# A change to a kernel

A Trainium2 kernel in raw Bass. Each change is traced through the code before it is run; then its result is given, and at the end why.

## The inputs

From the reference program:

~~~python
D_MODEL = 1024
BATCH = 1
SEQ = 512
DEPTH = 1
GRID_W = 64
CTX_LEN = 256
N_MIXERS = 4
D_FF = 4 * D_MODEL
N_MOD = 6
EPS = 1e-6
CONV_W = 3
HG_HEAD_DIM = 128
HG_HEADS = D_MODEL // HG_HEAD_DIM
HG_CHUNK = 32
S5_GROUP = 16
S5_GROUPS = D_MODEL // S5_GROUP
S5_STATE = 64
S5_DT_MIN = 1e-3
S5_DT_MAX = 1e-1
NA_HEADS = 16
NA_HEAD_DIM = D_MODEL // NA_HEADS
NA_ROWS = 8
NA_COLS = 16
NA_STRIP = 2 * NA_COLS
DEPTH_2 = 2
N_ATTN_HEADS = 8
HEAD_DIM = D_MODEL // 16
ATTN_DIM = N_ATTN_HEADS * HEAD_DIM
Q_BLOCK = 128
FORGET_BIAS_MEAN = 3.0
POOL_WINDOWS = (2, 4, 8, 16)
N_POOL_GROUPS = len(POOL_WINDOWS)
POOL_GROUP_DIM = D_MODEL // 8
POOL_DIM = N_POOL_GROUPS * POOL_GROUP_DIM
EVEN_IN_DIM = 3 * ATTN_DIM + N_ATTN_HEADS + POOL_DIM
EVEN_MIX_DIM = ATTN_DIM + POOL_DIM
CONV_DIM = D_MODEL
CONV_WIDTH = 31
D_FF_2 = 2816
FFN_CONV_WIDTH = 3
N_EVEN = (DEPTH_2 + 1) // 2
N_ODD = DEPTH_2 // 2
_drawn_inputs = setup_inputs
def setup_inputs(seed=0):
    out = dict(first_inputs(seed))
    for name, value in second_inputs(seed + 1).items():
        if name != "x":
            out[name + "_2"] = value
    return out
def setup_inputs(seed=0):
    import zlib
    import numpy as np
    out = dict(_drawn_inputs(seed))
    spreads = {}
    factors = {'norm_gains': 3.136,
     'even_q_norm_g_2': 6.268,
     'even_k_norm_g_2': 4.957,
     'odd_dw_b_2': 3.386,
     'odd_ln_b_2': 6.951,
     'ffn_conv_b_2': 3.341,
     'odd_norm_g_2': 3.405,
     'odd_ln_g_2': 3.218}
    for name, (base, spread) in spreads.items():
        noise = np.random.default_rng([zlib.crc32(name.encode()), seed]).standard_normal(out[name].shape)
        drawn = base * np.exp(spread * noise) if base else spread * noise
        out[name] = jnp.asarray(drawn.astype(out[name].dtype))
    for name, factor in factors.items():
        out[name] = (out[name] * factor).astype(out[name].dtype)
    return out
~~~

## The kernel

This version passes the check below. Parts that the changes do not touch are left out, as marked.

~~~python
from contextlib import ExitStack
import concourse.bass as bass
from concourse import mybir
F32 = mybir.dt.float32
F32R = mybir.dt.float32r
ALU = mybir.AluOpType
ACT = mybir.ActivationFunctionType
AX = mybir.AxisListType
ds = bass.ds
P = 128
T = 512
TB = T // P
D = 1024
DC = D // P
# ... lines 15 to 17 left out
HEADS, DH = 8, 64
WINDOWS = (2, 4, 8, 16)
WINDOW_STEPS = sum(w.bit_length() - 1 + w - 1 for w in WINDOWS)
TAPS = 31
PADU = TAPS - 1
TAPS_PE = (0, 3, 4, 4, 4, 5, 9, 10)
# ... lines 24 to 30 left out
UW = 256
# ... lines 32 to 34 left out
U_EVEN = U_MLP + 32
U_EOUT = U_EVEN + 8
U_PW1 = U_EOUT + 4 + 34
U_PW2 = U_PW1 + 8
# ... lines 39 to 41 left out
ROWS, TILE_ROWS = {}, []
# ... lines 43 to 54 left out
TILE_COL = [sum(TILE_ROWS[:t]) for t in range(VT)]
TURNED = ((0, 1), (1, 5), (5, VT))
S_EPS, S_BF, S_CS, S_MOD, S_DUMP = 0, 1, 2, 10, 58
S_MN, S_RS, S_RR = 112, 120, 128
S_GS0, S_MG0, S_GS1, S_MG1, S_Q8, S_RT, S_B1 = 66, 74, 82, 90, 98, 100, 104
S_2MG0 = S_GS0
ST_X0, ST_Y0, ST_X1, ST_Y1, ST_X2, ST_F0, ST_X3, ST_F1 = range(8)
# ... lines 62 to 70 left out
    return (FIRST, FIRST + 1, None)[u] if u < FIRST else u + 2
def scaled_tap(n, k):
# ... lines 73 to 78 stand in the diff
    return 9 * (stat - sum(other < stat for other in SUMMED_BY_PE)) - 2 * sum(other < stat for other in TWO_BY_PE)
def squares_before(stat):
    return 8 * (stat - (stat > ST_X1))
ROOT_LATE = (ST_X2, ST_F0, ST_F1)
EVEN_COLUMNS = (1544, 1800, 0, 512, 256, 768, 1024, 1280)
# ... lines 84 to 89 stand in the diff
        base = (nc.sbuf_base + 63) // 64 * 64
        def at(name, kib, shape, dt=F32):
            return nc.alloc_sbuf_tensor_at(name, shape, dt, offset=base + int(kib * 1024))
        def sem(name):
            return ctx.enter_context(nc.semaphore(name))
# ... lines 95 to 101 stand in the diff
        RAW_3 = at("RAW_3", 56, [P, 8, UW])
        WH_3 = at("WH_3", 64, [P, 8, UW], F32R)
        WL_3 = at("WL_3", 72, [P, 8, UW], F32R)
        CR = at("CR", 48, [97, HEADS, T])
        UP = at("UP", 64, [P, 4, 16 + T])
        PA = at("PA", 72.5, [P, 2, 16 + T])
        RAW = at("RAW", 80, [P, 2, 8, UW])
        WH = at("WH", 96, [P, 2, 8, UW], F32R)
        WL = at("WL", 112, [P, 2, 8, UW], F32R)
        Y = at("Y", 128, [P, DC, T])
        XROW = at("XROW", 128, [P, TB, D])
        ARAW_2 = at("ARAW_2", 128, [P, 2, 8, UW])
        QK = at("QK", 128, [P, 8, T])
        HHP = at("HHP", 128, [P, 8, T], F32R)
        UPAD = at("UPAD", 128, [P, DC, PADU + T])
        VCOL = at("VCOL", 145, [P, sum(TILE_ROWS)])
# ... lines 118 to 124 stand in the diff
        FH = at("FH", 176.5, [P, 8, P], F32R)
        FL = at("FL", 180.5, [P, 8, P], F32R)
        DG = at("DG", 172.5, [P, 2, max(TAPS_PE), P])
        PIVOT = at("PIVOT", 186.5, [P, T])
        CP = at("CP", 48, [P, 8, T])
# ... lines 130 to 139 stand in the diff
        CA = at("CA", 188.5, [8, 2, 256 + T])
        ZP = at("ZP", 196.5, [P, 2, 2 + T])
        R = at("R", 200.75, [P, T])
        SQ = at("SQ", 202.75, [P, T])
        IDENT = at("IDENT", 204.75, [P, P], F32R)
        ONES = at("ONES", 205.25, [P, P])
        BD = at("BD", 205.75, [P, P])
        MASK = at("MASK", 206.25, [P, P], F32R)
        small = at("small", 206.75, [P, 136])
        PS_ = ctx.enter_context(nc.psum_tensor("PSUM", [P, 8, T], F32))
        ST_BANK, COL_BANK = 4, 5
        TURN_BANKS, LAST_BANKS = (6, 7, 4, 5), (2, 3, 6, 7)
        TAP_BANKS, SUM_BANK, SQUARE_BANK = ((4, 5), (6, 7)), 4, 5
# ... lines 153 to 156 left out
        def sc_(k, n=1):
            return small[:, k:k + n]
# ... lines 159 to 164 left out
        s_x, s_h = sem("input_chunk_ready"), sem("hidden_chunk_ready")
# ... lines 166 to 179 left out
        sp_t, sp_y, sp_h = sem("split_scaled"), sem("split_shifted"), sem("split_hi")
        sp_g = sem("unscaled_split_hi")
        s_rt, s_rc, s_vr = sem("root_turned"), sem("root_columns"), sem("last_v_rows")
# ... lines 183 to 185 left out
        f_z, f_t, f_y, f_s, f_p, f_h = (sem("ffn_" + x) for x in ("z", "centre", "taps", "silu", "product", "hi"))
        s_fw, s_fh, s_fl, s_f = sem("forget_w"), sem("forget_w_hi"), sem("forget_w_lo"), sem("forget_logits")
        e_f, e_a, e_c, e_cr = sem("logit_biased"), sem("logit_act"), sem("cumsum_step"), sem("decay_rows")
# ... lines 189 to 198 stand in the diff
                                             ("scaled_taps", "scaled_taps_added", "chunk", "first_chunks_centred",
                                              "first_mean", "first_mean_copied", "minus_mean_weights"))
# ... lines 201 to 203 left out
        n_c, n_t, n_a, n_h = (sem("ln_" + x) for x in ("centred", "scaled", "silu", "hi"))
        s_zero = sem("pads_cleared")
# ... lines 206 to 216 left out
        def first_unit(u, i):
            k = slice(2 * i, 2 * i + 2)
# ... lines 219 to 224 stand in the diff
        def _(sp):
            def load(u, j, w, c0, k0=0, kn=8):
                if isinstance(u, int) and u < FIRST + 2:
                    sp.wait_ge(s_lo0, pieces(3, u - FIRST))
                else:
                    sp.wait_ge(s_lo, halves(u - 2, 2))
                sp.dma_start(RAW[:, j, 0:kn, :], w[:, k0:k0 + kn, ds(c0, UW)]).then_inc(s_raw[j], 16)
            def load_mod(a):
                if a == 9:
                    sp.wait_ge(s_ap, 3)
                else:
                    sp.wait_ge(s_ad, 3 if a == 8 else a - 5)
                sp.dma_start(ARAW[:, a % 2], ada[:, :, a * UW:a * UW + UW]).then_inc(s_ar[a % 2], 16)
            def load_first_mod(i, part):
                a = (4 + i, i)[part]
                if i == 1:
                    sp.wait_ge(s_xt, DC)
                elif i >= 2:
                    sp.wait_ge((s_ad, s_ap)[part], i - 1)
                dst, done = ((ARAW, s_ar), (ARAW_2, s_ar2))[i % 2]
                sp.dma_start(dst[:, part], ada[:, :, a * UW:a * UW + UW]).then_inc(done[part], 16)
# ... lines 246 to 253 left out
            def rows(name, ap, n):
                t, r = ROWS[name]
                sp.dma_start(VROW[r:r + n, t, :], ap).then_inc(s_vin if t else s_vin0, 16)
# ... lines 257 to 291 left out
            sp.dma_start(small[0:8, S_BF:S_BF + 1], i["even_b_f_2"].rearrange("a h -> h a")).then_inc(s_vin2, 16)
# ... lines 293 to 306 left out
            for g in range(4):
                if g == 3:
                    sp.wait_ge(s_ad, 20)
                    sp.dma_start(FRAW[:, :, :], ein[:, :, 1536:1536 + P]).then_inc(s_fw, 16)
                    sp.dma_start(WP[:, :, :], i["even_w_pool_2"][0].rearrange("g c d -> c g d")).then_inc(s_wp, 16)
                with sp.Fori(0, 2) as it:
                    for j in range(2):
                        load(it * 2 + (U_MLP + 8 * g + j), j, w_in, it * (2 * UW) + (g * D + j * UW))
                with sp.Fori(0, 2) as it:
                    for j in range(2):
# ... lines 317 to 333 stand in the diff
                for first, steps, kn in GROUPS:
                    with sp.Fori(0, steps) as it:
                        load(it * 2 + u, 0, up, it * UW + first * UW)
                        load(it * 2 + (u + 1), 1, up, it * UW + (F2 + first * UW))
                    u += 2 * steps
                    with sp.Fori(0, 2) as it:
                        for j in range(2):
                            load(it * 2 + (u + j), j, down, it * (2 * UW) + j * UW, 2 * first, kn)
# ... lines 342 to 345 left out
            for n in range(DC):
                sp.wait_ge(s_lo, halves(U_PW1 + n - 2, 2))
                sp.dma_start(RAW[:, n % 2, :, 0:P], pw1[:, :, 0, n * P:n * P + P]).then_inc(s_raw[n % 2], 16)
                sp.dma_start(RAW[:, n % 2, :, P:UW], pw1[:, :, 1, n * P:n * P + P]).then_inc(s_gate[n % 2], 16)
# ... lines 350 to 354 left out
            for n in range(3):
                sp.wait_ge(s_yc, 2 * n + 4)
                sp.dma_start(rows_out[:, :, n * UW:n * UW + UW], XROW[:, :, n * UW:n * UW + UW]).then_inc(s_out, 16)
            for b in range(TB):
                sp.wait_ge(s_ya, b + 1)
                sp.dma_start(out[0, b * P:b * P + P, 3 * UW:D], XROW[:, b, 3 * UW:D]).then_inc(s_out, 16)
            sp.wait_ge(s_out, 16 * (3 + TB))
        @block.gpsimd
        def _(pool):
# ... lines 364 to 371 left out
            for h in range(2):
                pool.wait_ge(s_const, 3 + h)
                pool.memset(BD[h * DH:h * DH + DH, h * DH:h * DH + DH], 1.0).then_inc(s_const, 1)
# ... lines 375 to 392 left out
            pool.memset(UP[:, :, 0:16], 0.0).then_inc(s_zero, 1)
# ... lines 394 to 406 left out
            for g, w in enumerate(WINDOWS):
                for t in range(w - 1):
                    pool.wait_ge(e_w, step)
# ... lines 410 to 415 stand in the diff
                for k in range(1, TAPS_ADD[n]):
                    before = added_tap(n, k)
# ... lines 418 to 446 left out
        def _(act):
# ... lines 448 to 474 left out
            def split_shift(m, gs, sh, chunks=range(DC)):
                for c in chunks:
                    act.wait_ge(sp_t, 8 * m + c + 1)
                    act.activation(TF[:, c % 2, :], TA[:, c % 2, :], ACT.Identity, scale=sc_(gs + c),
                                   bias=sc_(sh + c)).then_inc(sp_y, 1)
# ... lines 480 to 567 left out
            act.activation(FH[:, :, :], FRAW[:, :, :], ACT.Copy).then_inc(s_fh, 1)
# ... lines 569 to 584 left out
            act.activation(CA[:, 0, 0:T], CA[:, 0, 0:T], ACT.Exp, scale=-1.0).then_inc(e_a, 1)
            act.wait_ge(e_a, 2)
            act.activation(CA[:, 0, 0:T], CA[:, 0, 0:T], ACT.Ln, bias=ONES[0:8, 0:1]).then_inc(e_a, 1)
# ... lines 588 to 591 left out
            def tile_roots(m):
                for n in (m, m + 1):
                    act.wait_ge(s_hn, n + 1)
                    act.activation(SQT[:, QK_TILES[n], :], PS_[:, 6 + n % 2, :], ACT.Ln, bias=sc_(S_EPS), scale=1.0 / DH
                                   ).then_inc(e_ln, 1)
                for n in (m, m + 1):
                    act.wait_ge(e_ln, n + 1)
                    act.activation(SQT[:, QK_TILES[n], :], SQT[:, QK_TILES[n], :], ACT.Exp, scale=-0.5).then_inc(e_r, 1)
            for p in range(7):
                hi_half(U_EVEN + p + 2, p % 2, 0)
                hi_half(U_EVEN + p + 2, p % 2, 1)
                if 2 <= p < 6:
# ... lines 604 to 648 stand in the diff
                    hi_half(u + 2, 0, 0)
                    hi_half(u + 2, 0, 1)
# ... lines 651 to 656 left out
            for u in range(U_EOUT, U_EOUT + 4):
                out_window(ST_F0, u, 2 * (u - U_EOUT), "ffn_norm", 0)
            rms(ST_F0, 1.0 / D)
# ... lines 660 to 665 left out
            def feed_forward(layer, next_stat):
# ... lines 667 to 669 left out
                for first, steps, kn in GROUPS:
                    with act.Fori(0, steps) as it:
                        for j, half in ((0, 0), (1, NG)):
                            hi_half(it * 2 + (u + 2 + j), j, 0)
                            for c in range(2):
# ... lines 675 to 678 left out
                                act.activation(TA[:, c, :], ZP[:, c, 2:T + 2], ACT.Identity,
                                               scale=col(f"fw{layer}2", it * 2 + (half + 2 * first + c)),
                                               bias=col(f"fb{layer}", it * 2 + (half + 2 * first + c))).then_inc(f_t, 1)
# ... lines 682 to 725 left out
            def diagonals(n):
                if n >= 3:
                    act.wait_ge(g_m, n - 2)
                for k in range(TAPS_PE[n]):
                    act.activation(DG[:, n % 2, k, :], IDENT[:, :].bitcast(F32), ACT.Copy,
                                   scale=col("dw_w0", 8 * (TAPS - TAPS_PE[n] + k) + n)).then_inc(g_d, 1)
            act.preload_act_table_set(SIGMOID)
            for n in range(DC):
# ... lines 734 to 746 left out
                if n == 2:
                    act.wait_ge(g_n, 1)
                    act.activation(PIVOT[:, :], PS_[:, TAP_BANKS[0][0], :], ACT.Copy).then_inc(g_c, 1)
                act.wait_ge(g_u, n + 1)
                for k in range(TAPS_ADD[n]):
# ... lines 752 to 754 left out
                    act.activation(PRD[:, before % RING, :] if k else CP[:, n, :], UPAD[:, n, tap:tap + T], ACT.Copy,
                                   scale=col("dw_w0", 8 * tap + n)).then_inc(g_p, 1)
# ... lines 757 to 763 left out
                elif n == 5:
                    square_chunk(2)
                    square_chunk(3)
                elif n == 6:
# ... lines 768 to 771 left out
            act.activation(TF[:, 0, :], PS_[:, SUM_BANK, :], ACT.Square, scale=1.0 / D).then_inc(n_d, 1)
            act.wait_ge(n_v, 1)
            act.activation(R[:, :], R[:, :], ACT.Ln, bias=sc_(S_EPS)).then_inc(n_l, 1)
            act.wait_ge(n_l, 1)
            act.activation(R[:, :], R[:, :], ACT.Exp, scale=-0.5).then_inc(n_r, 1)
            act.preload_act_table_set(SILU)
# ... lines 778 to 784 stand in the diff
                act.activation(HH[:, c, :], TF[:, c % 2, :], ACT.Copy).then_inc(n_h, 1)
            act.preload_act_table_set(LN_EXP)
            for u in range(U_PW2, U_PW2 + 4):
                out_window(ST_F1, u, 2 * (u - U_PW2), "ffn_norm", 8)
            rms(ST_F1, 1.0 / D)
# ... lines 790 to 794 left out
        def _(dve):
            tt, stt = dve.tensor_tensor, dve.scalar_tensor_tensor
            def lo_half(u, j, half, kn=8):
                dve.wait_ge(s_hi, halves(u, half + 1))
                a, b = (0, 4) if half == 0 else (4, kn)
                tt(WL[:, j, a:b, :], RAW[:, j, a:b, :], WH[:, j, a:b, :].bitcast(F32), ALU.subtract).then_inc(s_lo, 1)
# ... lines 801 to 828 left out
            def split(m, gs=None, gain=None, k=0):
# ... lines 830 to 834 left out
                for c in range(DC):
                    dve.wait_ge(sp_h, 8 * m + c + 1)
                    if gain is None:
                        tt(XL[:, c, :], TF[:, c % 2, :], XH[:, c, :].bitcast(F32), ALU.subtract).then_inc(s_x, 1)
                    else:
                        stt(XL[:, c, :], TA[:, c % 2, :], col(gain, k + c), XH[:, c, :].bitcast(F32), ALU.mult,
# ... lines 841 to 847 stand in the diff
                stt(XL[:, c, :], X[:, c, :], col(gain, k + c), XH[:, c, :].bitcast(F32), ALU.mult, ALU.subtract
                    ).then_inc(s_x, 1)
# ... lines 850 to 860 left out
            def residual_window(u, j, n, stat=None, dst=X, first=False, prep=True, gain=None, k=0):
                dve.wait_ge(s_mm, u + 1)
                for c in range(2):
                    d = dst[:, ds(n + c, 1), :] if not isinstance(n, int) else dst[:, n + c:n + c + 1, :]
                    src = PS_[:, 2 * j + c:2 * j + c + 1, :]
                    ins = dve.tensor_copy(d, src) if first else tt(d, src, d, ALU.add)
                    if stat is not None:
                        ins.then_inc(s_xu, 1)
                    elif c == 1:
                        ins.then_inc(s_ev, 1)
# ... lines 871 to 1089 left out
            def log_decays():
                dve.wait_ge(e_a, 3)
                stt(TF[0:8, 1, :], CA[:, 1, 0:T], 0.0, CA[:, 0, 0:T], ALU.min, ALU.subtract).then_inc(e_c, 1)
# ... lines 1093 to 1101 left out
            def scaled_head(n):
                lo, hi, pair = n % 2 * DH, n % 2 * DH + DH, n // 2
                dve.wait_ge(e_r, 4 if pair < 2 else 8)
                if n >= 2:
                    dve.wait_ge(a_s, 4 * n - 4)
                stt(QS[0:DH, n % 2, :], QK[lo:hi, pair, :], small[lo:hi, S_Q8:S_Q8 + 1], SQT[lo:hi, pair, :],
                    ALU.mult, ALU.mult).then_inc(a_qk, 1)
                stt(KS[0:DH, n % 2, :], QK[lo:hi, pair + 4, :], col("k_g")[lo:hi, :], SQT[lo:hi, pair + 4, :],
                    ALU.mult, ALU.mult).then_inc(a_qk, 1)
            for p in range(8):
                u, j = U_EVEN + p, p % 2
                dve.wait_ge(s_mm, u + 1)
                if p < 2:
                    dve.wait_ge(s_zero, 1)
# ... lines 1116 to 1121 left out
                elif p < 6:
# ... lines 1123 to 1125 left out
                    dve.wait_ge(e_q, m + 2)
                    dve.tensor_copy(sc_(S_DUMP), sc_(S_EPS)).then_inc(s_ev, 1)
# ... lines 1128 to 1136 stand in the diff
                    lo_half(u + 2, j, 1)
                if p < 3:
                    running_sum(p)
                if p == 1:
                    dve.wait_ge(s_rt, 1)
                    dve.tensor_copy(sc_(S_RT, TB), PS_[:, ST_BANK, 0:TB]).then_inc(s_rc, 1)
                if p == 2:
                    dve.wait_ge(s_f, 1)
                    dve.memset(QS[64:97, :, :], 0.0).then_inc(s_zero, 1)
                    dve.memset(KS[64:97, :, :], 0.0).then_inc(s_zero, 1)
                    dve.wait_ge(s_zero, 3)
                    dve.memset(QS[96:97, :, :], 1.0)
                    dve.memset(KS[64:65, :, :], -1.0).then_inc(s_zero, 1)
                if p == 6:
                    dve.wait_ge(e_w, WINDOW_STEPS)
                    for g, w in enumerate(WINDOWS):
                        stt(UP[:, g, 16:], POOLED[g][:, :], 1.0 / w, UP[:, g, 16:], ALU.mult, ALU.subtract
# ... lines 1154 to 1173 stand in the diff
                    lo_half(U_EOUT + 1, 1, s // 10)
                if s % 4 == 0 and 12 <= s < 28:
                    g = s // 4 - 3
# ... lines 1177 to 1185 stand in the diff
            def feed_forward(layer, next_stat):
                u = U_FFN[layer]
                t0 = 4 * 11 * layer
                dve.memset(ZP[:, :, 0:2], 0.0)
                dve.wait_ge(s_r, (ST_F0, ST_F1)[layer] + 1)
                for first, steps, kn in GROUPS:
                    with dve.Fori(0, steps) as it:
                        for j, half in ((0, 0), (1, NG)):
# ... lines 1194 to 1218 left out
                            if j == 1:
                                for c in range(2):
                                    n = it * 2 + c
                                    dve.wait_ge(f_h, it * 2 + (t0 // 2 + 2 * first + c + 1))
                                    tt(HL[:, ds(n, 1), :], TF[:, c:c + 1, :], HH[:, ds(n, 1), :].bitcast(F32),
                                       ALU.subtract).then_inc(s_h, 1)
# ... lines 1225 to 1315 left out
        def _(pe):
            def product(u, j, mh, ml, kn=8, ready=None, base_=0, stat=None):
                pe.wait_ge(s_ev, u - 1)
                for k in range(kn):
                    if k == 0 or k == 4:
                        pe.wait_ge(s_lo, halves(u, k // 4 + 1))
                    pe.wait_ge(ready, base_ + k + 1)
                    if stat is not None and k == 5:
                        channel_sum(stat)
                    for c in range(2):
                        wh, wl = (w[:, j, k, c * P:c * P + P] for w in (WH, WL))
                        o = PS_[:, 2 * j + c, :]
                        pe.matmul(o, wh, mh[:, k, :], start=(k == 0), stop=False)
                        pe.matmul(o, wh, ml[:, k, :], start=False, stop=False)
                        mm = pe.matmul(o, wl, mh[:, k, :], start=False, stop=(k == kn - 1))
                mm.then_inc(s_mm, 1)
            def first_chunk(u, units, mh, ml, base_, s_hi_chunk, hi):
                pe.wait_ge(s_hi_chunk, hi)
                for j in units:
                    pe.wait_ge(s_lo, halves(u + j, 1))
                    for c in range(2):
                        wh, wl = (w[:, j, 0, c * P:c * P + P] for w in (WH, WL))
                        pe.matmul(PS_[:, 2 * j + c, :], wh, mh[:, 0, :], start=True, stop=False)
                        pe.matmul(PS_[:, 2 * j + c, :], wl, mh[:, 0, :], start=False, stop=False)
                pe.wait_ge(s_x, base_ + 1)
                for j in units:
                    for c in range(2):
                        pe.matmul(PS_[:, 2 * j + c, :], WH[:, j, 0, c * P:c * P + P], ml[:, 0, :], start=False, stop=False)
            def two_units(u, mh, ml, base_, s_hi_chunk, hi):
                pe.wait_ge(s_ev, u)
                first_chunk(u, (0, 1), mh, ml, base_, s_hi_chunk, hi)
                for first, last, units in ((1, 5, (0, 1)), (5, 8, (0,)), (5, 8, (1,))):
                    for k in range(first, last):
                        pe.wait_ge(s_x, base_ + k + 1)
                        for j in units:
                            if k == 4:
                                pe.wait_ge(s_lo, halves(u + j, 2))
                            for c in range(2):
                                wh, wl = (w[:, j, k, c * P:c * P + P] for w in (WH, WL))
                                o = PS_[:, 2 * j + c, :]
                                pe.matmul(o, wh, mh[:, k, :], start=False, stop=False)
                                pe.matmul(o, wh, ml[:, k, :], start=False, stop=False)
                                mm = pe.matmul(o, wl, mh[:, k, :], start=False, stop=(k == 7))
                    if last == 8:
                        mm.then_inc(s_mm, 1)
            def x_units(u0, n, base_):
                with pe.Fori(0, n // 2) as it:
                    for j in range(2):
                        product(it * 2 + (u0 + j), j, XH, XL, 8, s_x, base_)
# ... lines 1365 to 1405 left out
            def turn_vectors(nth):
                t0, t1 = TURNED[nth]
                for t in range(t0, t1):
                    n, at_ = TILE_ROWS[t], TILE_COL[t] - TILE_COL[t0]
                    tr = pe.transpose(PS_[:, COL_BANK, at_:at_ + n], VROW[0:n, t, :], IDENT[0:n, 0:n].bitcast(F32))
                tr.then_inc(s_vt, 1)
            def first_product(u, k):
                raw, hi, lo = first_unit(u, k // 2)
                mm = None
                for c in range(2):
# ... lines 1416 to 1419 left out
                    mm = pe.matmul(o, wl, XH[:, k, :], start=False, stop=(k == 7))
# ... lines 1421 to 1530 left out
            for k in range(8):
# ... lines 1532 to 1538 left out
                else:
# ... lines 1540 to 1544 left out
                    mm = pe.matmul(o, FL[:, k, :], XH[:, k, :], start=False, stop=(k == 7))
                    if k == 7:
                        mm.then_inc(s_f, 1)
                    for c in range(2):
# ... lines 1549 to 1552 left out
                        mm = pe.matmul(o, wl, XH[:, k, :], start=False, stop=(k == 7))
                    if k == 7:
                        mm.then_inc(s_mm, 1)
# ... lines 1556 to 1558 left out
            for b in range(TB):
                mm = pe.matmul(PS_[:, ST_BANK, b:b + 1], R[0:1, b * P:b * P + P], ONES[0:1, 0:1], start=True, stop=True)
            mm.then_inc(s_rt, 1)
# ... lines 1562 to 1571 left out
            for j in range(2):
# ... lines 1573 to 1575 left out
                for b in range(TB):
                    o = PS_[:, 2 * j + b // 2, b % 2 * UW:b % 2 * UW + UW]
                    for k in range(8):
                        xh, xl = (x[:, k, b * P:b * P + P] for x in (XH, XL))
                        pe.matmul(o, xh, WH[:, j, k, :], start=(k == 0), stop=False)
                        pe.matmul(o, xl, WH[:, j, k, :], start=False, stop=False)
                        mm = pe.matmul(o, xh, WL[:, j, k, :], start=False, stop=(k == 7))
                mm.then_inc(s_mm, 1)
                if j == 0:
                    head_sums(6)
            pe.wait_ge(s_zero, 4)
            pe.wait_ge(e_ln, 8)
            pe.wait_ge(s_ev, U_EVEN + 7)
            pe.wait_ge(s_wp, 16)
            for s in range(4 * HEADS + 3):
# ... lines 1591 to 1597 stand in the diff
                        pe.wait_ge(a_e, s - 2)
                    bank = PS_[:, S_BANKS[s % 3], :]
                    pe.matmul(bank[:, 0:n], QS[:, h % 2, qb * P:qb * P + P], KS[:, h % 2, 0:n], start=True, stop=True)
                    pe.matmul(bank[:, n - P:n], IDENT[:, :], MASK[:, :], start=False, stop=True,
                              skip_group_check=True).then_inc(a_s, 1)
# ... lines 1603 to 1626 stand in the diff
                        pe.wait_ge(s_x, 24 + g)
                    pe.matmul(PS_[:, POOL_BANK, :], WP[:, g, :], UP[:, g, 16:], start=True, stop=True).then_inc(s_pm, 1)
            def out_chunk(u, n):
                j = u % 2
# ... lines 1631 to 1642 stand in the diff
                    pe.matmul(o, wh, xh, start=(n == 0), stop=False)
                    pe.matmul(o, wh, xl, start=False, stop=False)
# ... lines 1645 to 1659 stand in the diff
            for u in (U_EOUT + 2, U_EOUT + 3):
                for n in range(8):
                    out_chunk(u, n)
            def first_two(u, base_, kn):
                for k0, k1, j in ((0, 4, 0), (0, 4, 1), (4, kn, 0), (4, kn, 1)):
# ... lines 1665 to 1667 left out
                    for k in range(k0, k1):
                        pe.wait_ge(s_h, base_ + k + 1)
                        for c in range(2):
                            wh, wl = (w[:, j, k, c * P:c * P + P] for w in (WH, WL))
                            o = PS_[:, 2 * j + c, :]
                            pe.matmul(o, wh, HH[:, k, :], start=(k == 0), stop=False)
                            pe.matmul(o, wh, HL[:, k, :], start=False, stop=False)
                            mm = pe.matmul(o, wl, HH[:, k, :], start=False, stop=(k == kn - 1))
                    if k1 == kn:
                        mm.then_inc(s_mm, 1)
            def feed_forward(layer):
# ... lines 1679 to 1689 stand in the diff
                    elif layer == 0:
                        first_two(u, h + 2 * first, kn)
                        product(u + 2, 0, HH, HL, kn, s_h, h + 2 * first)
                        product(u + 3, 1, HH, HL, kn, s_h, h + 2 * first)
# ... lines 1694 to 1696 left out
            def turned(nth, n):
                for half in range(2):
                    bank = TURN_BANKS[(nth + half) % 4]
                    for b in range(2):
                        for c in range(2):
                            tr = pe.transpose(PS_[:, bank, b * UW + c * P:b * UW + c * P + P],
                                              X[:, 2 * n + c, (2 * half + b) * P:(2 * half + b) * P + P], IDENT[:, :].bitcast(F32))
                    tr.then_inc(s_yt, 1)
            def last_columns(u, base_, kn):
# ... lines 1706 to 1716 left out
                for b in range(TB):
# ... lines 1718 to 1724 left out
                    for k in range(kn):
                        xh, xl = (x[:, k, b * P:b * P + P] for x in (HH, HL))
                        pe.matmul(o, xh, WH[:, j, k, :], start=(k == 0), stop=False)
                        pe.matmul(o, xl, WH[:, j, k, :], start=False, stop=False)
                        mm = pe.matmul(o, xh, WL[:, j, k, :], start=False, stop=(k == kn - 1))
# ... lines 1730 to 1735 left out
            def chunk_sums(n):
                pe.wait_ge(g_x, n + 1)
                mm = pe.matmul(PS_[:, SUM_BANK, :], ONES[:, :], CV[:, n, :], start=False, stop=(n == DC - 1))
                if n == DC - 1:
                    mm.then_inc(n_1, 1)
# ... lines 1741 to 1751 left out
            def taps(n):
# ... lines 1753 to 1758 left out
                for k in range(TAPS_PE[n]):
# ... lines 1760 to 1763 left out
                    mm = pe.matmul(o, DG[:, n % 2, k, :], UPAD[:, n, tap:tap + T], start=(k == 0),
                                   stop=(n == 1 and k == TAPS_PE[n] - 1))
                if n >= 2:
                    mm = pe.matmul(o, MASK[:, :].bitcast(F32), CV[:, 0, :], start=False, stop=True)
                mm.then_inc(g_m, 1)
            def unit_with_taps(n):
# ... lines 1770 to 1782 stand in the diff
                        pe.matmul(o, wh, XH[:, k, :], start=(k == 0), stop=False)
                        pe.matmul(o, wh, XL[:, k, :], start=False, stop=False)
                        mm = pe.matmul(o, wl, XH[:, k, :], start=False, stop=(k == 7))
                mm.then_inc(s_mm, 1)
# ... lines 1787 to 1791 left out
                    pe.matmul(PS_[:, TAP_BANKS[0][0], :], MASK[:, :].bitcast(F32), CV[:, 0, :], start=True, stop=True
                              ).then_inc(g_n, 1)
# ... lines 1794 to 1802 stand in the diff
        "even_pool_scale_2", "even_w_out_2", "odd_norm_g_2", "odd_w_pw1_2", "odd_dw_w_2", "odd_dw_b_2",
        "odd_ln_g_2", "odd_ln_b_2", "odd_w_pw2_2", "ffn_norm_g_2", "ffn_w_up_2", "ffn_conv_w_2",
# ... lines 1805 to 1819 left out
~~~

## The check

Each version is built for the chip and then run in the instruction-level simulator with its race detector on. The run must end, and the outputs must be finite and agree with the reference within bounds. A version can fail by a data race, a semaphore race, a deadlock, NaN or inf, wrong values, a read of memory that it has not written, or a refusal by the build. The simulator fills memory that was never written with NaN and refuses most reads of bytes that still belong to an earlier tile.

## Change 1, to the kernel above

~~~diff
--- before.py
+++ after.py
@@ -73,6 +73,10 @@
     return sum(TAPS_ADD[:n]) + k
 def added_tap(n, k):
     return scaled_tap(n, k) - n - 1
+def copied_by_act(k):
+    return k - (k + 3) // 4
+def copied_by_dve(k):
+    return (k + 3) // 4
 SUMMED_BY_PE = (ST_X0, ST_X1, ST_X2)
 TWO_BY_PE = (ST_Y0, ST_Y1, ST_X3)
 def sum_steps(stat):
@@ -84,6 +88,7 @@
 QK_TILES = (0, 1, 4, 5, 2, 3, 6, 7)
 POOL_TILES = (0, 1, 4, 5)
 S_BANKS, POOL_BANK = (0, 1, 2), 3
+PT_HEAD = 3 * 384 + T
 def program(nc, i, out):
     ctx = ExitStack()
     with ctx:
@@ -95,7 +100,9 @@
         X = at("X", 0, [P, DC, T])
         XH = at("XH", 16, [P, DC, T], F32R)
         XL = at("XL", 32, [P, DC, T], F32R)
-        OT = at("OT", 16, [P, TB, T])
+        PR = at("PR", 16, [P, 2, T])
+        RI = at("RI", 20, [P, 2, T])
+        ON = at("ON", 24, [P, 2, T])
         HH = at("HH", 48, [P, 8, T], F32R)
         HL = at("HL", 64, [P, 8, T], F32R)
         VROW = at("VROW", 48, [P, VT, P])
@@ -118,7 +125,7 @@
         MACC = at("MACC", 148.5, [P, 6 * D])
         SQT = at("SQT", 148.5, [P, 8, T])
         HLP = at("HLP", 148.5, [P, 8, T], F32R)
-        V = at("V", 164.5, [P, TB, T])
+        VA = at("VA", 164.5, [P, TB, HEADS // 2, 3, DH])
         CV = at("CV", 148.5, [P, DC, T])
         ARAW = at("ARAW", 172.5, [P, 2, 8, UW])
         FRAW = at("FRAW", 172.5, [P, 8, P])
@@ -130,10 +137,9 @@
         PRD = at("PRD", 64, [P, RING, T])
         SQS = at("SQS", 76, [P, T])
         WP = at("WP", 184.5, [P, 4, P])
-        QS = at("QS", 172.5, [97, 2, T])
-        KS = at("KS", 176.5, [97, 2, T])
-        PR = at("PR", 180.5, [P, 2, T])
-        PT = at("PT", 188.5, [P, 2, T])
+        QS = at("QS", 176.5, [97, 2, T])
+        KS = at("KS", 180.5, [97, 2, T])
+        PT = at("PT", 186.5, [P, PT_HEAD + 5 * 384])
         TA = at("TA", 188.5, [P, 2, T])
         TF = at("TF", 192.5, [P, 2, T])
         POOLED = [at("POOLED0", 186.5, [P, T])] + [at(f"POOLED{g}", 192.5 + 2 * g, [P, T]) for g in (1, 2, 3)]
@@ -189,10 +195,10 @@
         e_q, e_sq, s_hn, e_ln, e_r = (sem("qk_" + x) for x in ("chunk", "squared", "head_sum", "ln", "rms"))
         e_u, e_w = sem("pool_input"), sem("window_step")
         s_wp, e_mx, s_pm, e_ph = sem("pool_w"), sem("pool_mixed"), sem("pool_product"), sem("pool_hi")
-        a_qk, a_row = sem("head_qk"), sem("head_decay_rows")
-        a_s, a_min, a_e, a_rr = (sem("attn_" + x) for x in ("scores", "min", "exp", "recip"))
-        a_t, a_tc, a_o, a_oe = (sem("attn_" + x) for x in ("turned", "copied", "out", "out_copied"))
-        a_ot, a_h = sem("attn_out_turned"), sem("attn_out_hi")
+        a_qk, a_row = sem("head_qk"), [sem("decay_rows_even"), sem("decay_rows_odd")]
+        a_s, a_min, a_e, a_one = (sem("attn_" + x) for x in ("scores", "min", "exp", "ones"))
+        a_t, a_tc, a_td, a_o = (sem("attn_" + x) for x in ("turned", "copied_act", "copied_dve", "out_and_sums"))
+        a_ln, a_ri, a_on, a_h, a_x = (sem("attn_" + x) for x in ("sum_ln", "sum_recip", "out_scaled", "out_hi", "out_lo"))
         g_s, g_u, g_v, g_o, g_d, g_m = (sem("conf_" + x) for x in
                                         ("sigmoid", "input", "tap", "scaled_sum_added", "diagonals", "taps_pe"))
         g_p, g_a, g_x, g_z, g_n, g_c, g_k = (sem("conf_" + x) for x in
@@ -219,6 +225,11 @@
             if u < 2:
                 return RAW[:, 1 - u, k, :], WH[:, 1 - u, k, :], WL[:, 1 - u, k, :]
             return RAW_3[:, k, :], WH_3[:, k, :], WL_3[:, k, :]
+        def turned_step(k):
+            at_, qb = k // 4 % 2 * PT_HEAD, k % 4
+            return PT[:, at_ + qb * P:at_ + qb * P + (qb + 1) * 384].rearrange("p (b n) -> p b n", n=384)[:, :, 0:P]
+        def turned_keys(h, b):
+            return PT[:, h % 2 * PT_HEAD + b * T:h % 2 * PT_HEAD + b * 384 + T]
         def wview(name, layer=0):
             return i[name][layer].rearrange("(k p) n -> p k n", p=P)
         @block.sync
@@ -317,17 +328,30 @@
                         load(it * 2 + (U_MLP + 8 * g + 4 + j), j, w_out, it * (2 * UW) + j * UW, 8 * g)
                 if g == 0:
                     load_mod(23)
+            def decay_rows(n):
+                if n >= 2:
+                    sp.wait_ge(a_s, 4 * n - 4)
+                sp.dma_start(QS[64:65, n % 2, :], CR[64:65, n, :]).then_inc(a_row[n % 2], 16)
+                sp.dma_start(KS[96:97, n % 2, :], CR[96:97, n, :]).then_inc(a_row[n % 2], 16)
             for p in range(8):
                 load(U_EVEN + p, p % 2, ein, EVEN_COLUMNS[p])
                 if p == 6:
                     sp.wait_ge(e_c, 11)
                     sp.dma_start(CR[64:65, :, :], CA[:, 1, 256:256 + T]).then_inc(e_cr, 16)
                     sp.dma_start(CR[96:97, :, :], CA[:, 1, 256:256 + T]).then_inc(e_cr, 16)
+                    sp.wait_ge(e_cr, 32)
+                    sp.wait_ge(s_zero, 4)
+                    decay_rows(0)
+                    decay_rows(1)
             eout = wview("even_w_out_2")
             load(U_EOUT, 0, eout, 0)
             load(U_EOUT + 1, 1, eout, UW)
             load(U_EOUT + 2, 0, eout, 2 * UW)
+            decay_rows(2)
+            decay_rows(3)
             load(U_EOUT + 3, 1, eout, 3 * UW)
+            for n in range(4, HEADS):
+                decay_rows(n)
             def feed_forward(layer):
                 up, down = wview("ffn_w_up_2", layer), wview("ffn_w_down_2", layer)
                 u = U_FFN[layer]
@@ -410,6 +434,8 @@
                     pool.tensor_scalar(POOLED[g][:, t:t + 1], POOLED[g][:, t:t + 1], float(w) / (t + 1), 0.0,
                                        ALU.mult, ALU.add).then_inc(e_w, 1)
                     step += 1
+            pool.wait_ge(s_f, 1)
+            pool.memset(VA[:, :, :, 1, :], 1.0).then_inc(a_one, 1)
             pool.wait_ge(a_s, 8 * (HEADS // 2))
             pool.memset(MASK[:, :].bitcast(F32), -1.0 / P).then_inc(g_k, 1)
             def add_scaled(n):
@@ -604,45 +630,49 @@
                     tile_squares(2 * (p - 2))
                 if p >= 3:
                     tile_roots(2 * (p - 3))
-            def decay_rows(n):
-                act.wait_ge(e_cr, 32)
-                act.wait_ge(a_qk, 2 * n + 2)
-                act.activation(QS[64:65, n % 2, :], CR[64:65, n, :], ACT.Copy).then_inc(a_row, 1)
-                act.activation(KS[96:97, n % 2, :], CR[96:97, n, :], ACT.Copy).then_inc(a_row, 1)
-            def turned_exponentials(k):
-                n = (k % 4 + 1) * P
-                act.wait_ge(a_t, k + 1)
-                if k >= 2:
-                    act.wait_ge(a_o, k - 1)
-                act.activation(PT[:, k % 2, 0:n], PS_[:, 4 + k % 2, 0:n], ACT.Copy).then_inc(a_tc, 1)
-            decay_rows(0)
-            decay_rows(1)
             act.wait_ge(s_rc, 1)
             act.wait_ge(s_mm, U_EVEN + 8)
             for b in (2, 3):
-                act.activation(V[:, b, UW:2 * UW], PS_[:, 3, b % 2 * UW:b % 2 * UW + UW], ACT.Copy, scale=sc_(S_RT + b)
-                               ).then_inc(s_vr, 1)
-            for s in range(4 * HEADS + 2):
-                if s >= 2:
-                    turned_exponentials(s - 2)
+                act.activation(VA[:, b, 2:4, 0:3:2, :], PS_[:, 3, b % 2 * UW:b % 2 * UW + UW].rearrange(
+                    "p (c e d) -> p c e d", e=2, d=DH), ACT.Copy, scale=sc_(S_RT + b)).then_inc(s_vr, 1)
+            act.wait_ge(e_cr, 32)
+            act.wait_ge(e_mx, 4)
+            for s in range(4 * HEADS + 7):
+                if 2 <= s < 4 * HEADS + 2 and (s - 2) % 4:
+                    k = s - 2
+                    act.wait_ge(a_t, k + 1)
+                    if k >= 8:
+                        act.wait_ge(a_o, k // 4 - 1)
+                    act.activation(turned_step(k), PS_[:, 4 + k % 2, 0:(k % 4 + 1) * P].rearrange("p (b n) -> p b n", n=P),
+                                   ACT.Copy).then_inc(a_tc, 1)
                 if s < 4 * HEADS:
                     n = (s % 4 + 1) * P
+                    if s >= 2:
+                        act.wait_ge(a_t, s - 1)
                     act.wait_ge(a_min, s + 1)
                     act.activation(PR[:, s % 2, 0:n], PS_[:, S_BANKS[s % 3], 0:n], ACT.Exp, scale=-1.0,
-                                   bias=sc_(S_MN + s % 8), accum_out=sc_(S_RS + s % 8)).then_inc(a_e, 1)
+                                   bias=sc_(S_MN + s % 8)).then_inc(a_e, 1)
                 if s == 3 or s == 6:
                     hi_half(U_EOUT + 1, 1, s // 6)
-                if s % 4 == 1 and 5 <= s < 4 * HEADS - 4:
-                    decay_rows(s // 4 + 1)
-                if s % 4 == 3 and 11 <= s < 27:
+                if s % 4 == 3 and s >= 7:
+                    n = s // 4 - 1
+                    sums, to = (slice(DH, P), slice(0, DH))[::1 - n % 2 * 2]
+                    act.wait_ge(a_o, n + 1)
+                    if n >= 4:
+                        act.wait_ge(a_on, n - 3)
+                    act.activation(RI[to, n // 2 % 2, :], PS_[sums, 6 + n % 2, :], ACT.Ln).then_inc(a_ln, 1)
+                    act.wait_ge(a_ln, n + 1)
+                    act.activation(RI[to, n // 2 % 2, :], RI[to, n // 2 % 2, :], ACT.Exp, scale=-1.0).then_inc(a_ri, 1)
+                if s % 8 == 5 and s >= 13:
+                    c = s // 8 - 1
+                    act.wait_ge(a_on, 2 * c + 2)
+                    act.activation(HH[:, c, :], ON[:, c % 2, :], ACT.Copy).then_inc(a_h, 1)
+                if s % 4 == 2 and 10 <= s < 26:
                     g = s // 4 - 2
                     act.wait_ge(s_pm, g + 1)
                     act.wait_ge(a_qk, 8)
                     act.activation(HHP[:, POOL_TILES[g], :], PS_[:, POOL_BANK, :], ACT.Copy, scale=col("pool_scale", g)
                                    ).then_inc(e_ph, 1)
-            for c in range(4):
-                act.wait_ge(a_ot, 4 * c + 4)
-                act.activation(HH[:, c, :], PS_[:, 4 + c, :], ACT.Copy).then_inc(a_h, 1)
             def out_window(stat, u, n, gain, k):
                 first = u in (U_EOUT, U_PW2)
                 if first:
@@ -778,7 +808,7 @@
             for c in range(DC):
                 act.wait_ge(n_t, c + 1)
                 if c >= 2:
-                    act.wait_ge(s_x, 48 + c - 1)
+                    act.wait_ge(s_x, 44 + c - 1)
                 act.activation(TF[:, c % 2, :], CV[:, c, :] if c else CP[:, 0, :], ACT.Silu, scale=col("ln_g", c),
                                bias=col("ln_b", c)).then_inc(n_a, 1)
                 act.wait_ge(n_a, c + 1)
@@ -841,7 +871,7 @@
                             ALU.subtract).then_inc(s_x, 1)
                     if c + 2 < DC:
                         if gain is not None:
-                            dve.wait_ge(s_x, (0, 8, 40)[m] + c + 1)
+                            dve.wait_ge(s_x, (0, 8, 36)[m] + c + 1)
                         scaled(c + 2)
             def lo_unscaled(stat, c, gain, k):
                 dve.wait_ge(sp_g, 8 * ROOT_LATE.index(stat) + c + 1)
@@ -1128,9 +1158,9 @@
                 else:
                     dve.wait_ge(s_rc, 1)
                     for b in range(TB if p == 6 else 2):
-                        ins = dve.tensor_scalar(V[:, b, (p - 6) * UW:(p - 5) * UW],
-                                                PS_[:, 2 * j + b // 2, b % 2 * UW:b % 2 * UW + UW], sc_(S_RT + b), None,
-                                                ALU.mult)
+                        ins = dve.tensor_scalar(VA[:, b, 2 * p - 12:2 * p - 10, 0:3:2, :],
+                                                PS_[:, 2 * j + b // 2, b % 2 * UW:b % 2 * UW + UW].rearrange(
+                                                    "p (c e d) -> p c e d", e=2, d=DH), sc_(S_RT + b), None, ALU.mult)
                     ins.then_inc(s_ev, 1)
                 if p < 7:
                     lo_half(u + 2, j, 0)
@@ -1154,20 +1184,28 @@
                             ).then_inc(e_mx, 1)
                     scaled_head(0)
                     scaled_head(1)
-            for s in range(4 * HEADS + 4):
+            dve.wait_ge(e_cr, 32)
+            for s in range(4 * HEADS + 7):
                 if s < 4 * HEADS:
                     n = (s % 4 + 1) * P
                     dve.wait_ge(a_s, s + 1)
                     dve.tensor_reduce(sc_(S_MN + s % 8), PS_[:, S_BANKS[s % 3], 0:n], AX.X, ALU.min).then_inc(a_min, 1)
-                if 2 <= s < 4 * HEADS + 2:
-                    dve.wait_ge(a_e, s - 1)
-                    dve.reciprocal(sc_(S_RR + (s - 2) % 8), sc_(S_RS + (s - 2) % 8)).then_inc(a_rr, 1)
-                if s >= 4:
-                    k = s - 4
-                    dve.wait_ge(a_o, k + 1)
-                    dve.wait_ge(a_rr, k + 1)
-                    dve.tensor_scalar(OT[:, k % 4, k // 4 * DH:k // 4 * DH + DH], PS_[:, 6 + k % 2, 0:DH],
-                                      sc_(S_RR + k % 8), None, ALU.mult).then_inc(a_oe, 1)
+                if s % 4 == 2 and s < 4 * HEADS:
+                    k = s - 2
+                    dve.wait_ge(a_t, k + 1)
+                    if k >= 8:
+                        dve.wait_ge(a_o, k // 4 - 1)
+                    dve.tensor_copy(turned_step(k), PS_[:, 4 + k % 2, 0:P].rearrange("p (b n) -> p b n", n=P)
+                                    ).then_inc(a_td, 1)
+                if s % 4 == 0 and s >= 8:
+                    n = s // 4 - 2
+                    mine = slice(n % 2 * DH, n % 2 * DH + DH)
+                    dve.wait_ge(a_ri, n + 1)
+                    tt(ON[mine, n // 2 % 2, :], PS_[mine, 6 + n % 2, :], RI[mine, n // 2 % 2, :], ALU.mult).then_inc(a_on, 1)
+                if s % 8 == 6 and s >= 14:
+                    c = s // 8 - 1
+                    dve.wait_ge(a_h, c + 1)
+                    tt(HL[:, 4 + (c + 1) % 4, :], ON[:, c % 2, :], HH[:, c, :].bitcast(F32), ALU.subtract).then_inc(a_x, 1)
                 if s % 4 == 0 and 4 <= s < 4 * HEADS - 4:
                     scaled_head(s // 4 + 1)
                 if s == 6 or s == 10:
@@ -1177,9 +1215,6 @@
                     dve.wait_ge(e_ph, g + 1)
                     stt(HLP[:, POOL_TILES[g], :], PS_[:, POOL_BANK, :], col("pool_scale", g),
                         HHP[:, POOL_TILES[g], :].bitcast(F32), ALU.mult, ALU.subtract).then_inc(s_x, 1)
-            for c in range(4):
-                dve.wait_ge(a_h, c + 1)
-                tt(HL[:, c, :], PS_[:, 4 + c, :], HH[:, c, :].bitcast(F32), ALU.subtract).then_inc(s_x, 1)
             clear_sum(ST_F0)
             for u in range(U_EOUT, U_EOUT + 4):
                 residual_window(u, u % 2, 2 * (u - U_EOUT), ST_F0, gain="ffn_norm")
@@ -1591,7 +1626,7 @@
                 if s < 4 * HEADS:
                     h, qb, n = s // 4, s % 4, (s % 4 + 1) * P
                     pe.wait_ge(a_qk, 2 * h + 2)
-                    pe.wait_ge(a_row, 2 * h + 2)
+                    pe.wait_ge(a_row[h % 2], 32 * (h // 2 + 1))
                     if s == 2:
                         pe.wait_ge(s_ev, U_EVEN + 8)
                     if s >= 3:
@@ -1603,24 +1638,28 @@
                 if 2 <= s < 4 * HEADS + 2:
                     k = s - 2
                     pe.wait_ge(a_e, k + 1)
-                    if k >= 2:
-                        pe.wait_ge(a_tc, k - 1)
+                    if k >= 2 and k % 4 == 2:
+                        pe.wait_ge(a_td, copied_by_dve(k - 1))
+                    elif k >= 2:
+                        pe.wait_ge(a_tc, copied_by_act(k - 1))
                     for b in range(k % 4 + 1):
                         tr = pe.transpose(PS_[:, 4 + k % 2, b * P:b * P + P], PR[:, k % 2, b * P:b * P + P],
                                           IDENT[:, :].bitcast(F32))
                     tr.then_inc(a_t, 1)
-                if s == 3:
-                    pe.wait_ge(s_vr, 2)
-                if s >= 3:
-                    k = s - 3
-                    pe.wait_ge(a_tc, k + 1)
-                    if k >= 2:
-                        pe.wait_ge(a_oe, k - 1)
-                    for b in range(k % 4 + 1):
-                        mm = pe.matmul(PS_[:, 6 + k % 2, 0:DH], PT[:, k % 2, b * P:b * P + P],
-                                       V[:, b, k // 4 * DH:k // 4 * DH + DH], start=(b == 0), stop=(b == k % 4))
+                if s % 4 == 2 and s >= 6:
+                    n = s // 4 - 1
+                    if n == 0:
+                        pe.wait_ge(s_vr, 2)
+                        pe.wait_ge(a_one, 1)
+                    if n >= 2:
+                        pe.wait_ge(a_on, n - 1)
+                    pe.wait_ge(a_tc, copied_by_act(4 * n + 4))
+                    pe.wait_ge(a_td, copied_by_dve(4 * n + 4))
+                    for b in range(TB):
+                        mm = pe.matmul(PS_[:, 6 + n % 2, b * P:T], VA[:, b, n // 2, n % 2:n % 2 + 2, :],
+                                       turned_keys(n, b), start=(b == 0), stop=(b == TB - 1), skip_group_check=True)
                     mm.then_inc(a_o, 1)
-                if s % 4 == 2 and 10 <= s < 26:
+                if s % 4 == 1 and 9 <= s < 25:
                     g = s // 4 - 2
                     pe.wait_ge(e_mx, g + 1)
                     if g:
@@ -1631,12 +1670,15 @@
                 if n < 4:
                     k, xh, xl = 4 + n, HHP[:, POOL_TILES[n], :], HLP[:, POOL_TILES[n], :]
                 else:
-                    k, xh, xl = n - 4, HH[:, n - 4, :], HL[:, n - 4, :]
+                    k, xh, xl = n - 4, HH[:, n - 4, :], HL[:, 4 + (n - 3) % 4, :]
                 if n == 0:
                     pe.wait_ge(s_lo, halves(u, 2))
                     if u >= U_EOUT + 2:
                         pe.wait_ge(s_ev, u - 1)
-                pe.wait_ge(s_x, 24 + n + 1)
+                if n < 4:
+                    pe.wait_ge(s_x, 24 + n + 1)
+                else:
+                    pe.wait_ge(a_x, n - 3)
                 for c in range(2):
                     wh, wl = (w[:, j, k, c * P:c * P + P] for w in (WH, WL))
                     o = PS_[:, 2 * j + c, :]
@@ -1645,15 +1687,9 @@
                     mm = pe.matmul(o, wl, xh, start=False, stop=(n == 7))
                 if n == 7:
                     mm.then_inc(s_mm, 1)
-            for n in range(4):
-                out_chunk(U_EOUT, n)
-            pe.wait_ge(a_oe, 32)
-            for c in range(4):
-                for b in range(TB):
-                    pe.transpose(PS_[:, 4 + c, b * P:b * P + P], OT[:, b, c * P:c * P + P], IDENT[:, :].bitcast(F32)
-                                 ).then_inc(a_ot, 1)
-            for n in range(4):
-                out_chunk(U_EOUT + 1, n)
+            for u in (U_EOUT, U_EOUT + 1):
+                for n in range(4):
+                    out_chunk(u, n)
             for u in (U_EOUT, U_EOUT + 1):
                 for n in range(4, 8):
                     out_chunk(u, n)
@@ -1679,11 +1715,11 @@
                 u, h = U_FFN[layer], 40 + 22 * layer
                 for first, steps, kn in GROUPS:
                     if first == 0:
-                        product(u, 0, XH, XL, 8, s_x, 32 if layer == 0 else 56, (ST_F0, ST_F1)[layer])
-                        product(u + 1, 1, XH, XL, 8, s_x, 32 if layer == 0 else 56)
-                        x_units(u + 2, 2 * steps - 2, 32 if layer == 0 else 56)
+                        product(u, 0, XH, XL, 8, s_x, 28 if layer == 0 else 52, (ST_F0, ST_F1)[layer])
+                        product(u + 1, 1, XH, XL, 8, s_x, 28 if layer == 0 else 52)
+                        x_units(u + 2, 2 * steps - 2, 28 if layer == 0 else 52)
                     else:
-                        x_units(u, 2 * steps, 32 if layer == 0 else 56)
+                        x_units(u, 2 * steps, 28 if layer == 0 else 52)
                     u += 2 * steps
                     if first + steps < 11:
                         h_units(u, 4, h + 2 * first, kn)
@@ -1770,13 +1806,13 @@
                 u, j = U_PW1 + n, n % 2
                 pe.wait_ge(s_ev, u - 1)
                 if n == 0:
-                    first_chunk(u, (0,), XH, XL, 40, sp_h, 16 + 1)
+                    first_chunk(u, (0,), XH, XL, 36, sp_h, 16 + 1)
                 for k in range(1 if n == 0 else 0, 8):
                     if k == 0 or k == 4:
                         pe.wait_ge(s_lo, halves(u, k // 4 + 1))
                     if k == 4 and n >= 2:
                         taps(n - 1)
-                    pe.wait_ge(s_x, 40 + k + 1)
+                    pe.wait_ge(s_x, 36 + k + 1)
                     for c in range(2):
                         wh, wl = (w[:, j, k, c * P:c * P + P] for w in (WH, WL))
                         o = PS_[:, 2 * j + c, :]
@@ -1794,9 +1830,9 @@
             taps(DC - 1)
             chunk_sums(DC - 1)
             keep_busy(5, TAP_BANKS[1][1])
-            two_units(U_PW2, HH, HL, 48, n_h, 1)
+            two_units(U_PW2, HH, HL, 44, n_h, 1)
             for j in range(2):
-                product(U_PW2 + 2 + j, j, HH, HL, 8, s_x, 48)
+                product(U_PW2 + 2 + j, j, HH, HL, 8, s_x, 44)
             feed_forward(1)
 _INS = ["x", "c", "ada_w", "ada_b", "norm_gains", "mlp_w_in", "mlp_w_out", "sc_w_in", "sc_conv", "sc_w_out",
         "even_norm_g_2", "even_w_in_2", "even_b_f_2", "even_q_norm_g_2", "even_k_norm_g_2", "even_w_pool_2",
~~~

### Trace

**Step 1. The hunks in order.**
- `copied_by_act/dve`: split the turn-copy count between two semaphores.
- `PT_HEAD = 3*384+T` = 1664.
- OT goes. PR, RI, ON sit at 16, 20, 24 KiB, over XH.
- V becomes VA `[P,4,4,3,64]` at 164.5.
- QS 176.5, KS 180.5, PT 186.5 with 3584 columns.
- Semaphores: a_row becomes a pair; a_one, a_td, a_ln, a_ri, a_on, a_x are new; a_rr, a_oe, a_ot go.
- `turned_step`, `turned_keys` index PT.
- SP: decay rows become DMAs.
- Pool: memset of VA slot 1.
- ACT: VA copies, three turn copies in four, Ln/Exp of sums, HH inside the loop, pool copy one step earlier.
- DVE: VA, one turn copy in four, ON, HL tiles 4 to 7.
- PE: one output product per head, banks 6/7; pool product at s=9,13,17,21; out_chunk order.
- s_x bases drop by 4.

**Step 2. Space.** VA holds 3072 floats, 12 KiB: 164.5 to 176.5. QS ends at 180.5, KS at 184.5, WP at 186.5. PT takes 14336 bytes, 14 KiB, ending at 200.5; R starts at 200.75. Nothing live there is overlapped by size.

**Step 3. PT indexing.** `turned_step` puts query block qb, key block b at `at_+qb*128+b*384`. `turned_keys(h,b)` reads `at_+b*512` to `at_+b*384+512`. For b=0: 0 to 512; b=1: 512 to 896; b=2: 1024 to 1280; b=3: 1536 to 1664. Key block 1 with qb=1 starts at 128+384=512, and with qb=3 it ends at 384+384+128=896. Widths 512, 384, 256, 128 equal the output `b*P:T`. All bytes read are written. For the odd slot the longest view ends at 1664+384+1536=3584, inside PT.

**Step 4. Output layout.** Slots are (even V, ones, odd V). Even n takes slots 0:2, so rows 0:64 hold the output and 64:128 the sums; odd n is reversed. `[::1-n%2*2]` gives sums=64:128, to=0:64 for n=0 and the reverse for n=1. `mine` is 0:64, then 64:128. The slices agree. The b=0 product starts the whole 512 columns, and later ones add to subsets whose bits it set, as the Trainium skill's PSUM page describes. The smallest score gives exp(0)=1, so each sum is at least 1 and Ln is finite.

**Step 5. VA's values.** p=6 writes pairs 0:2 for all b; p=7 writes pairs 2:4 for b=0,1 from bank 2; ACT writes b=2,3 from bank 3 after `s_mm >= U_EVEN+8`. PE waits `s_vr` 2, `a_one` 1, and `s_ev` U_EVEN+8 at s=2. Does the memset hit FRAW at 172.5? It waits `s_f` 1, after the products of FH and FL. The memset and the V copies are unordered, but slot 1 shares no byte with slots 0 and 2.

**Step 6. QS/KS over FH/FL.** The DVE memsets wait `s_f`; the row DMAs wait `s_zero` 4 and `e_cr` 32. They touch rows 64 and 96, while `scaled_head` writes 0:64, so no order between those is needed. `decay_rows(n)` waits `a_s` 4n-4: for n=2, 4, head 0's last score; for n=7, 24, head 5's last. PE waits `a_row[h%2]` at 32*(h//2+1). The next pair on that semaphore is issued only after that wait has passed and the scores ran, so 32 means both DMAs landed in full.

**Step 7. Can SP block?** At p=6 it waits for `e_cr` and for DVE's p=2 memsets, whose loads are already issued. `load(U_EOUT+3)` waits for DVE's s=10, which needs `a_s` 11 and thus rows of head 2, issued before. Row 4 follows and is needed at s=16. No cycle.

**Step 8. Turn copies.** k=0 on DVE, 1 to 3 on ACT, and so on. PE k=2 waits `a_td` (1+3)//4=1, step 0. k=3 waits `a_tc` 1, step 1. k=4 waits `a_tc` 2, step 2. k=5 waits 3; k=6 waits `a_td` 2, step 4. Middle head n=3: `copied_by_act(16)`=12, `copied_by_dve(16)`=4. Last n=7: 24 and 8. Bank 4/5 and PT reads are covered.

**Step 9. PT reuse.** k=8 waits `a_o` 1, head 0; k=31 waits `a_o` 6, head 5. First PT writes cover CA, POOLED and TF bytes: ACT waits `e_cr` 32 and `e_mx` 4, and DVE's first copy waits `a_t` 1, which follows ACT's exp and so those waits.

**Step 10. PR.** The first write follows `s_mm >= U_EVEN+8`, XH's last product. At s, `a_t >= s-1` covers transpose s-2, which read the same slot. S_MN slot s%8 is protected by PE's wait on `a_e` s-2.

**Step 11. Sums and ON.** PE n at s=4n+6, ACT at 4n+7, DVE at 4n+8: n=0 gives 6, 7, 8; n=7 gives 34, 35, 36, inside ranges 35, 39, 39. Bank 6+n%2 is rewritten after `a_on` n-1, head n-2. RI slot n//2%2 is rewritten for n=4 after `a_on` 1. The in-place Exp waits `a_ln`. ACT and DVE share a bank in turn through `a_ri`.

**Step 12. HH and HL.** ACT c at s=13,21,29,37 waits `a_on` 2c+2; DVE at 14,22,30,38 waits `a_h`. HH tile c lies over CR row c: head c's row DMA had landed before head 2c+1's output, as c ≤ 2c+1. HL tiles are 5, 6, 7, 4. Tile 5 (74 KiB) covers part of PA, finished by `e_w`. Tile 4 starts at 72 and meets UP's tail up to 72.25; it is written at s=38, after pool product 3 at s=21 was observed. ON slot 0 is rewritten at s=24, after `a_h` 1. `out_chunk` reads `4+(n-3)%4`, n=4 giving 5 and n=7 giving 4, on `a_x` n-3. These match.

**Step 13. Pool products.** PE s=9, ACT s=10, DVE s=12. Bank 3 was emptied by `s_vr` 2 at s=6. ACT's `a_qk` 8 is met at DVE s=8. PE s=13 waits `s_x` 25 from DVE s=12, which needs `a_s` 13 (issued at s=12) and `a_ri` 2 from ACT s=11. No cycle.

**Step 14. Banks after the loop.** PE has waited `a_e` 32 at s=33, so banks 0 to 2 are read; `out_chunk(U_EOUT,3)` waits `s_x` 28 before banks 2 and 3 are started.

**Step 15. s_x.** Pool ends at 28, the first FFN split 36, pw1 44, layer norm 52. The printed bases 28, 36, 44, 52 agree, with ACT's 44+c-1 and DVE's 36. Left-out lines with other s_x waits cannot be seen.

**Step 16. Operands.** Stationary VA is two adjacent 64-column runs, 128 columns. The ACT Ln moves rows 64:128 to 0:64, both aligned starts. ON's multiply has one PSUM input. Ln and Exp share a table set.

**Step 17. Weighing.** No fault was found. The riskiest new access is the PT write over CA, POOLED and the earlier head, closed by `act.wait_ge(e_mx, 4)`, `act.wait_ge(e_cr, 32)` and `act.wait_ge(a_o, k // 4 - 1)`. The remaining doubt is the strided VA operands and unseen lines. The forecast is a pass.

Verdict before the run: it passes the check (chance of passing: 84 in 100).

### Result

The version passed the check. It also gave the right result on a Trainium2 chip.

## Why change 1 passed

A near version read memory that it had not written, or went out of bounds:

~~~text
RuntimeError: Attempt to read data for sbuf tensor UP_62 (id: 19) accessed memory that's potentially conflicting with
  - HL_56 (line 97, 
~~~

From that version to this one:

~~~diff
--- before.py
+++ after.py
@@ -1206,5 +1206,5 @@
                     c = s // 8 - 1
                     dve.wait_ge(a_h, c + 1)
-                    tt(HL[:, 4 + c, :], ON[:, c % 2, :], HH[:, c, :].bitcast(F32), ALU.subtract).then_inc(a_x, 1)
+                    tt(HL[:, 4 + (c + 1) % 4, :], ON[:, c % 2, :], HH[:, c, :].bitcast(F32), ALU.subtract).then_inc(a_x, 1)
                 if s % 4 == 0 and 4 <= s < 4 * HEADS - 4:
                     scaled_head(s // 4 + 1)
@@ -1671,5 +1671,5 @@
                     k, xh, xl = 4 + n, HHP[:, POOL_TILES[n], :], HLP[:, POOL_TILES[n], :]
                 else:
-                    k, xh, xl = n - 4, HH[:, n - 4, :], HL[:, n, :]
+                    k, xh, xl = n - 4, HH[:, n - 4, :], HL[:, 4 + (n - 3) % 4, :]
                 if n == 0:
                     pe.wait_ge(s_lo, halves(u, 2))
~~~

The easiest place to break is the low half of the attention output, written inside the loop while `UP` is still live. `UP` runs from 64 to 72.25 KiB. `HL` also starts at 64, so its tile 4 covers 72 to 74 and shares the last 64 floats of `UP[:, 3]`. The pool product for g=3 reads those floats at PE's s=21.

The near version wrote `HL[:, 4 + c, :]`. Its c=0 goes to tile 4 at DVE's s=14, which needs only heads 0 and 1. PE's s=21 first waits `a_e` 19, which needs DVE's `a_min` of s=18, so the write comes before that read. The message names exactly this pair of tensors, a read of `UP` over `HL`. The instruction is likely the g=3 matmul, since no other chunk reaches 72 KiB.

Here `HL[:, 4 + (c + 1) % 4, :]` uses tiles 5, 6, 7, 4. Tile 4 is written at s=38, after `a_h` 4. That needs `a_on` 8, which needs head 7's product at PE's s=34, behind s=21 in PE order. `HL[:, 4 + (n - 3) % 4, :]` reads 5, 6, 7, 4 for n=4 to 7, so the values match too. The rule comes from the code's offsets and the message: no tile may be written over bytes that another tensor's later read still needs.

The trace in hindsight. The forecast was right. Step 12 decided it: it found that tile 4 "meets UP's tail up to 72.25", placed the write at s=38 and the pool product at s=21, and checked the reader's index. Step 17 ranked the PT write as the riskiest access, while the near version broke at the `HL` tile order that step 12 had closed.

Step 12's claim that PA is finished by `e_w` and step 15's remark about other `s_x` waits rest on left-out lines. The pass in the simulator and the right result on the chip settle the doubt about the strided VA operands and the unseen waits, for this version.

To carry over. When a result is moved earlier into a loop and written over a buffer placed at a fixed offset, compute the byte range of each tile, find the last read of what lies there, and check that the tile order puts the overlapping tile after it. Check that the reader uses the same permutation.
